# A change to a kernel

A Trainium2 kernel in raw Bass. Each change is traced through the code before it is run; then its result is given, and at the end why.

## The inputs

From the reference program:

~~~python
D_MODEL = 1024
BATCH = 1
SEQ = 512
DEPTH = 1
DEC_BATCH = 8
DEC_SEQ = 1
PAST_LEN = 1024
PAGE_SIZE = 128
POOL_WIDTH = 256
POOL_WINDOWS = (2, 4, 8, 16)
POOL_GROUPS = len(POOL_WINDOWS)
POOL_GROUP_DIM = POOL_WIDTH // POOL_GROUPS
POOL_BUF = max(POOL_WINDOWS) - 1
ATTN_HEADS = 6
HEAD_DIM = 64
ATTN_WIDTH = ATTN_HEADS * HEAD_DIM
DILATED = ((128, 1), (512, 4), (2048, 16))
ATTN_REACH = max(w for w, _ in DILATED)
ATTN_BLOCK = 128
CONV_WIDTH = D_MODEL - POOL_WIDTH - ATTN_WIDTH
CONV_KERNEL = 31
CONV_BUF = CONV_KERNEL - 1
MIX_WIDTH = POOL_WIDTH + ATTN_WIDTH + CONV_WIDTH
IN_PROJ_WIDTH = POOL_WIDTH + 3 * ATTN_WIDTH + 2 * CONV_WIDTH
N_EXPERTS = 32
TOP_K = 4
D_EXPERT = D_MODEL
SWIGLU_ALPHA = 1.702
SWIGLU_LIMIT = 7.0
MOE_BLOCK = 128
DEEPNORM_ALPHA = (2 * DEPTH) ** 0.25
DEEPNORM_BETA = (8 * DEPTH) ** -0.25
LN_EPS = 1e-5
kernel_name = "hymba_pool_dilated_conformer_moe_step"
~~~

The reference program's inputs, by name, type and shape:

~~~text
x_prompt: float32 [1, 512, 1024]
x_sample: float32 [8, 1, 1024]
state_pool: float32 [1, 8, 15, 256]
state_conv: float32 [1, 8, 30, 384]
cache_attn_k: float32 [1, 8, 1024, 6, 64]
cache_attn_v: float32 [1, 8, 1024, 6, 64]
w_in: float32 [1, 1024, 2176]
pool_w: float32 [1, 4, 64, 64]
pool_scale: float32 [1, 256]
conv_w: float32 [1, 31, 384]
conv_b: float32 [1, 384]
conv_ln_g: float32 [1, 384]
conv_ln_b: float32 [1, 384]
w_o: float32 [1, 1024, 1024]
ln1_g: float32 [1, 1024]
ln1_b: float32 [1, 1024]
router_w: float32 [1, 1024, 32]
router_b: float32 [1, 32]
expert_w_in: float32 [1, 32, 1024, 2048]
expert_b_in: float32 [1, 32, 2048]
expert_w_out: float32 [1, 32, 1024, 1024]
expert_b_out: float32 [1, 32, 1024]
ln2_g: float32 [1, 1024]
ln2_b: float32 [1, 1024]
~~~

## The kernel

This version passes the check below. Parts that the changes do not touch are left out, as marked.

~~~python
import math
from contextlib import ExitStack
import numpy as np
import concourse.bass as bass
from concourse import mybir
F32 = mybir.dt.float32
BF16 = mybir.dt.bfloat16
F16 = mybir.dt.float16
I32 = mybir.dt.int32
U32 = mybir.dt.uint32
ALU = mybir.AluOpType
ACT = mybir.ActivationFunctionType
AX = mybir.AxisListType
P = 128
D = 1024
KT = D // P
SEQ = 512
NS = 8
R = SEQ + NS
HALF = R // 2
NT = SEQ // P
POOLW, ATTW, CONVW = 256, 384, 384
# ... lines 23 to 30 left out
NE, TOPK = 32, 4
FF = 1024
FT = FF // P
ALPHA_N = 2.0 ** 0.25
EPS = 1e-5
SW_ALPHA, SW_LIMIT = 1.702, 7.0
MASKED = -1e30
FEW = P // 2
GS = 32
NQ = 4
QC = D // NQ
JG = 5
JR = JG * GS
MAXR = -(-R // GS)
# ... lines 45 to 53 stand in the diff
def _columns(widths):
    at, out = 0, {}
    for name, w in widths:
        out[name] = (at, at + w)
        at += w
    return out, at
CONST, NCONST = _columns([
    ("ident", P), ("tri", P), ("ones", P), ("mean", P), ("invw", 2), ("cnt", 2 * PBUF), ("wmask", 2 * PBUF),
    ("spread", NH * NS), ("headof", NH), ("sbias", 2 * P + 1), ("gather", NS),
    ("diag", NH * NS), ("quarter", 1), ("part", NT + 1), ("tile0", NT + 1), ("exp", NE),
    ("over", MAXN), ("job", 1), ("step", MAXR - 1), ("id32", GS), ("tie", NE), ("tie1", 1), ("place", NE)])
# ... lines 65 to 76 left out
def constants():
# ... lines 78 to 84 left out
    put("tri", (p[:, None] < p[None, :]))
# ... lines 86 to 97 left out
    put("gather", b[:, None] == np.arange(NS))
    hb = np.arange(NH * NS)
    put("diag", (h[:, None] == hb // NS) & (b[:, None] == hb % NS))
    put("quarter", p[:, None] // GS)
    put("part", np.tile(NQ * p[:, None], (1, NT + 1)))
    put("tile0", np.tile(NQ * P * np.arange(NT + 1), (P, 1)))
    put("exp", np.tile(np.arange(NE), (P, 1)))
    put("over", np.tile(JR * np.arange(MAXN), (P, 1)))
    put("job", p[:, None])
    put("step", np.tile(GS * np.arange(1, MAXR), (P, 1)))
# ... lines 108 to 111 left out
    put("id32", (p[:, None] % GS == np.arange(GS)) & (p[:, None] < 3 * NE))
    return c
def empty_lists():
    return np.tile(np.array([NQ * PAD0, 0.0], np.float32), (GS, NE * MAXQ, 1))
# ... lines 116 to 125 left out
class Chain:
    def __init__(self, eng, sem, base=0):
        self.eng, self.sem, self.base, self.n = eng, sem, base, 0
    def mark(self, ins):
        self.n += 1
        ins.then_inc(self.sem, 1)
        return self.n
    def wait(self, n=None):
        self.eng.wait_ge(self.sem, self.base + (self.n if n is None else n))
    def do(self, ins):
        self.mark(ins)
        self.wait()
def layer(nc, xT, x_prompt, x_sample, pool_prefix, conv_prefix, state_pool, state_conv, cache_k, cache_v,
# ... lines 139 to 141 left out
    x1_dram = nc.dram_tensor("x1_rows", [R, D], F32).ap()
    acc_dram = nc.dram_tensor("acc_rows", [R, D], F32).ap()
    lists_dram = nc.dram_tensor("list_rows", [GS, NE * MAXQ, 2], F32).ap()
    with ExitStack() as outer:
        def keep(name, shape, dt=F32):
            return outer.enter_context(nc.sbuf_tensor(name, shape, dt))
        def sem(name):
            return outer.enter_context(nc.semaphore(name))
        ring = keep("ring", [P, UNITS, 2048])
# ... lines 151 to 157 stand in the diff
            return cst[0:rows, lo:hi]
        unit_in = [sem(f"unit_in{u}") for u in range(UNITS)]
        lists_in = sem("lists_in")
        def load_unit(eng, e, j):
            src = e_in[bass.ds(e, 1), j] if j < KT else e_out[bass.ds(e, 1), j - KT]
            eng.dma_start(ring[:, j], src.rearrange("o p n -> p (o n)")).then_inc(unit_in[j], 16)
        first_block(nc, locals())
        moe_block(nc, locals())
def first_block(nc, o):
    xT, x_prompt, x_sample, w_in, w_o, cache_k, cache_v, state_pool, state_conv = (
        o[k] for k in "xT x_prompt x_sample w_in w_o cache_k cache_v state_pool state_conv".split())
    ring, lists, lists_in, jobs, count, brow, C, load_unit = (
        o[k] for k in "ring lists lists_in jobs count brow C load_unit".split())
    x1_dram, acc_dram, lists_dram = o["x1_dram"], o["acc_dram"], o["lists_dram"]
    flat = ring[:, :, :].rearrange("p c n -> p (c n)")
    win = flat[:, 0:KT * PROJ]
    ATTN_IN = POOLW + 3 * ATTW
    wtile = win.rearrange("p (t k n) -> p t k n", k=KT, n=P)
    def tiles_of(lo, hi):
        first = (lo - ATTN_IN) // P if lo >= ATTN_IN else (2 * CONVW + lo) // P
        return slice(first, first + (hi - lo) // P)
# ... lines 179 to 183 left out
    assert pt0 <= KT * 2 * CONVW
    pt = flat[:, pt0:pt0 + 2 * NT * SEQ].rearrange("p (u j q) -> p u j q", u=2, j=NT)
    wo0 = pt0 + 2 * NT * SEQ
    wo = flat[:, wo0:wo0 + KT * D].rearrange("p (k n) -> p k n", k=KT)
    kc0 = 6 * 4096 - NS * 2 * ATTW
    assert wo0 + KT * D <= kc0 and KT * PROJ <= kc0
    kc = flat[:, kc0:].rearrange("p (b t f) -> p b t f", b=NS, t=2)
    vc = kc
    with ExitStack() as ctx:
        def sb(name, shape, dt=F32):
            return ctx.enter_context(nc.sbuf_tensor(name, shape, dt))
        def bsem(name):
            return ctx.enter_context(nc.semaphore(name))
        xt = sb("xt", [P, KT, R])
        late = xt[:, :, :].rearrange("p k r -> p (k r)")
        l1g, l1b = late[:, 0:D], late[:, D:2 * D]
        x1t = late[:, 2 * D:4 * D].rearrange("p (u k r) -> p u k r", u=2, k=KT)
        mix = sb("mix", [P, KT, R])
# ... lines 202 to 213 left out
        x1 = conv[:, 0:2 * D].rearrange("p (u n) -> p u n", u=2)
        bout = conv[0:NE, 2 * D:3 * D]
        accs = [conv[:, 3 * D:4 * D], qT[:, :, :].rearrange("p i r -> p (i r)")[:, 0:D]]
        xtok = sb("xtok", [P, 2, D])
        ktok = xtok[:, 0, 0:2 * ATTW].rearrange("p (u f) -> p u f", u=2)
        ksam, qsam = xtok[0:NS, 1, 0:ATTW], xtok[0:NS, 1, ATTW:2 * ATTW]
        chan = sb("chan_sb", [P, NCHAN])
        pw = sb("pw", [P, 2, P])
        ppre = sb("ppre", [P, 2, NS, PBUF])
        cpre = sb("cpre", [P, 3, NS, CBUF])
        rw = sb("rw", [P, KT, NE])
        rb = sb("rb", [1, NE])
        st = sb("st", [NS + CBUF, POOLW + CONVW])
        ssc = up[:, 1, 2 * P:2 * P + 2 * NH * NS].rearrange("p (t c) -> p t c", t=2)
# ... lines 228 to 234 stand in the diff
        beats = late[0:NE, 2 * D + 28 * NE:2 * D + 29 * NE]
        own = late[0:NE, 2 * D + 29 * NE:2 * D + 29 * NE + 4]
        jw = late[0:1, 2 * D + 30 * NE:2 * D + 30 * NE + NWORD]
        btok = xtok[:, :, :].rearrange("p u n -> p (u n)")
        col48 = sb("col48", [NH * NS, 8])
        ps48 = sb("ps48", [P, 2, NH * NS])
        dg48 = sb("dg48", [NH * NS, NH * NS])
        dnew = sb("dnew", [NS, NH, NS])
        sn = sb("sn", [NS, NH])
# ... lines 244 to 263 left out
        spots = sb("spots", [P, NT + 1, TOPK], I32)
# ... lines 265 to 273 left out
        bT = [ctx.enter_context(nc.psum_tensor(f"bT{i}", [P, 512], F32)) for i in range(2)]
# ... lines 275 to 322 left out
        g_ready = bsem("gates_ready")
# ... lines 324 to 335 left out
        fields_ready = bsem("fields_ready")
# ... lines 337 to 352 left out
        def _(sp):
# ... lines 354 to 407 left out
            sp.dma_start(bout, o["e_bout"][0]).then_inc(ld["bout"], 16)
            stepped(sp, "pv2")
            sp.wait_ge(exp_done, nsteps)
            sp.wait_ge(normed, nsteps)
            for j in range(4):
                load_unit(sp, 0, j)
            stepped(sp, f"wo{NT}")
            for j in range(4, UNITS):
                load_unit(sp, 0, j)
# ... lines 417 to 424 stand in the diff
            nc.gpsimd.memset(u[:, :, 0:CBUF], 0.0).then_inc(zeroed, 1)
            nc.gpsimd.memset(up[:, :, 0:PBUF], 0.0).then_inc(zeroed, 1)
            nc.gpsimd.memset(memb[:, :, :], 0.0).then_inc(zeroed, 1)
            nc.gpsimd.memset(gates[:, :, :], 0.0).then_inc(zeroed, 1)
            nc.gpsimd.memset(chosen4[:, :, :], 0.0).then_inc(zeroed, 1)
            for part in range(3):
                gp.dma_start(btok[part * NE:(part + 1) * NE], o["e_brow"]).then_inc(ld["brow"], 16)
            gp.wait_ge(zeroed, 5)
            sp_ch = Chain(gp, split)
            sp_ch.do(nc.gpsimd.memset(brow[:, :, :, :], 0.0))
            gp.wait_ge(ld["brow"], 48)
            by_quarter = lambda lo, hi: btok[lo:hi].rearrange("p (a c n) -> p c a n", a=2, c=NQ)
            def keep_high(lo, hi):
                for c in range(NQ):
                    sp_ch.mark(nc.gpsimd.tensor_copy(brow[lo:hi, c], by_quarter(lo, hi)[:, c]))
                sp_ch.wait()
            def take_off(lo, hi):
                for c in range(NQ):
# ... lines 443 to 451 left out
            gp.sem_inc(brow_ready, 1)
            def load_rows(i):
                src = x_prompt[0, i * P:(i + 1) * P] if i < NT else x_sample[:, 0]
                gp.dma_start(xtok[0:rows(i), i % 2], src).then_inc(ld[f"xr{i % 2}"], 16)
            def list_rows(i):
                gp.wait_ge(placed_in_lists, i + 1)
                if i == 0:
                    gp.wait_ge(copied, 48)
                for k in range(TOPK):
                    nc.gpsimd.indirect_dma_start(
                        out=lists_dram.rearrange("s q c -> (s q) c"),
                        out_offset=bass.IndirectOffsetOnAxis(ap=spots[0:rows(i), i, k:k + 1], axis=0),
                        in_=pairs[0:rows(i), i, k], in_offset=None,
                        bounds_check=GS * NE * MAXQ - 1, oob_is_err=False).then_inc(listed, 16)
            for n in range(nsteps):
                gp.wait_ge(s_recip, n + 1)
                w = (n % NT + 1) * P
                if n == NS + 2:
                    gp.wait_ge(k_stored[0], 48)
                    gp.wait_ge(k_stored[1], 32)
                    gp.wait_ge(sn_done, 1)
# ... lines 473 to 476 left out
            gp.wait_ge(conv_out, 1)
            gp.wait_ge(ld["l1"], 32)
            for i in range(NT):
                m = rows(i)
                gp.wait_ge(x_scaled, i + 1)
# ... lines 482 to 489 left out
        def _(a):
# ... lines 491 to 494 left out
            a.dma_start(lists_dram, o["lists0"]).then_inc(copied, 16)
# ... lines 496 to 502 left out
            def evac(name, dst, src, scale=1.0, func=ACT.Copy):
# ... lines 504 to 516 left out
            nc.scalar.activation(st[0:PBUF + NS, 0:POOLW], bank("states")[0:PBUF + NS, 0, 0:POOLW], ACT.Copy
# ... lines 518 to 540 left out
            for n in range(nsteps + 4):
# ... lines 542 to 553 left out
                if n >= 4:
# ... lines 555 to 562 left out
                    nc.scalar.activation(pt[:, h % 2, 0:i + 1, i * P:(i + 1) * P],
                                         bT[m % 2][:, 0:(i + 1) * P].rearrange("p (j q) -> p j q", q=P),
                                         ACT.Copy).then_inc(pt_done, 1)
# ... lines 566 to 571 left out
            nc.scalar.activation(ps48[:, :, :], bank("probs")[:, 0, 0:2 * NH * NS].rearrange("p (t c) -> p t c", t=2),
                                 ACT.Copy).then_inc(act, 1)
# ... lines 574 to 583 left out
            def gates_turned(i):
                a.wait_ge(gT_done, i + 1)
                nc.scalar.activation(gT[:, 0:rows(i)], bS[1][0:NE, 0:rows(i)], ACT.Copy).then_inc(gT_ready, 1)
            for i in range(NT + 1):
# ... lines 588 to 590 left out
                for q in range(2):
                    a.wait_ge(x1T_done, 2 * i + q + 1)
                    nc.scalar.activation(x1t[:, i % 2, 4 * q:4 * q + 4, 0:m],
                                         bT[q][:, 0:4 * m].rearrange("p (k r) -> p k r", k=4), ACT.Copy
                                         ).then_inc(x1T_ready, 1)
                if i == 2:
                    a.wait_ge(sy_done, 3)
                    sy = bS[1][:, SY0:SY0 + 3 * 2 * NS].rearrange("p (g b j) -> p g b j", g=3, j=2)
                    nc.scalar.activation(mix[0:HD, 2:5, SEQ:R], sy[0:HD, :, :, 0], ACT.Copy).then_inc(act, 1)
                    nc.scalar.activation(mix[HD:P, 2:5, SEQ:R], sy[HD:P, :, :, 1], ACT.Copy).then_inc(sy_read, 1)
# ... lines 601 to 617 left out
        def _(pe):
# ... lines 619 to 622 left out
            def project(name, lo, waits):
# ... lines 624 to 626 left out
                for h in range(2):
                    if name == "gate0":
                        pe.wait_ge(ld["xt2" if h else "xt"], 16)
                    for k in range(KT):
                        mm = nc.tensor.matmul(b[:, h, 0:HALF], wtile[:, tiles_of(lo, lo + P).start, k],
                                              xt[:, k, h * HALF:(h + 1) * HALF], start=k == 0, stop=k == KT - 1)
# ... lines 633 to 681 left out
            def project_v(i):
                b = begin(f"v{i}")
                for k in range(KT):
                    mm = nc.tensor.matmul(b[0:rows(i), 0, 0:ATTW], xt[:, k, i * P:i * P + rows(i)],
                                          wtile[:, tiles_of(POOLW + 2 * ATTW, POOLW + 3 * ATTW), k],
                                          start=k == 0, stop=k == KT - 1)
# ... lines 688 to 693 left out
            def spread_query(s):
                b = begin(f"qb{s}")
                nc.tensor.matmul(b[:, 0, 0:ATTW], C("ident", NS)[:, s:s + 1].broadcast_to([NS, P]), qsam, start=True, stop=True
# ... lines 697 to 712 left out
            def sample_probs():
# ... lines 714 to 718 left out
                nc.tensor.matmul(b[0:NS, 1, 0:NH * NS], C("gather", NH * NS), dg48[:, :], start=True, stop=True
# ... lines 720 to 743 left out
            def turn(n):
# ... lines 745 to 748 left out
                for j in range(i + 1):
                    mm = nc.tensor.transpose(bT[n % 2][:, j * P:(j + 1) * P], pr[:, n % 3, j * P:(j + 1) * P],
# ... lines 751 to 772 left out
            def out_proj(i):
                b = begin(f"wo{i}")
                if i < NT:
                    for h in range(2):
                        for k in range(KT):
                            mm = nc.tensor.matmul(b[:, h], mix[:, k, i * P:(i + 1) * P],
                                                  wo[:, k, h * 512:(h + 1) * 512], start=k == 0, stop=k == KT - 1)
                else:
                    for k in range(KT):
                        for h in range(2):
                            mm = nc.tensor.matmul(b[h * FEW:h * FEW + NS, h], mix[:, k, SEQ:R],
                                                  wo[:, k, h * 512:(h + 1) * 512], start=k == 0, stop=k == KT - 1)
                mm.then_inc(pe_step, 1)
            def router(i):
                m = rows(i)
                pe.wait_ge(x1_ready, i + 1)
                for q in range(2):
                    if i >= 1:
                        pe.wait_ge(x1T_ready, 2 * i - 1 + q)
                    for k in range(4):
                        mm = nc.tensor.transpose(bT[q][:, k * m:(k + 1) * m], x1[0:m, i % 2, (4 * q + k) * P:(4 * q + k + 1) * P],
# ... lines 794 to 801 left out
                for k in range(KT):
                    if k % 4 == 0:
                        pe.wait_ge(x1T_ready, 2 * i + k // 4 + 1)
                    mm = nc.tensor.matmul(bS[0][0:m, 0:NE], x1t[:, i % 2, k, 0:m], rw[:, k], start=False,
                                          stop=k == KT - 1)
# ... lines 807 to 815 left out
            def expert_bias(i):
                m = rows(i)
                pe.wait_ge(g_ready, i + 1)
# ... lines 819 to 850 left out
                mm = nc.tensor.matmul(bS[0][0:NE, (NT + 3) * NE:(NT + 3) * NE + 1], memb[0:rows(j), j],
                                      trib[0:rows(j), 1, 0:1], start=j == 0, stop=j == NT)
            mm.then_inc(counted, 1)
            pe.wait_ge(placed_ready, 1)
            nc.tensor.matmul(bS[0][:, (NT + 4) * NE:(NT + 6) * NE], C("ones", NE),
                             placed.rearrange("p k e -> p (k e)"), start=True, stop=True).then_inc(ordered, 1)
            for i in (NT - 1, NT):
                expert_bias(i)
            pe.wait_ge(fields_ready, 1)
# ... lines 860 to 865 stand in the diff
            V = nc.vector
            ch = Chain(d, dve)
            d.wait_ge(zeroed, 5)
            def glu(i):
                stepped(d, f"a{i}")
                emptied(d, f"gate{i}")
                V.tensor_tensor(halves(u[:, i, CBUF:]), bank(f"a{i}")[:, :, 0:HALF], halves(sig[:, i]), ALU.mult
                                ).then_inc(freed(f"a{i}"), 1)
            def conv_taps(i, lo, hi):
# ... lines 875 to 898 left out
            for i in range(3):
                ch.mark(V.tensor_tensor(pre[:, i], cpre[:, i], taps[:, i, 0:CBUF].unsqueeze(1).broadcast_to([P, NS, CBUF]),
# ... lines 901 to 907 left out
            for i in range(3):
                ins = V.tensor_scalar(cy[:, i, SEQ:R], conv8[:, i], chn("cb")[:, i:i + 1], None, ALU.add)
                (ch.mark(ins) if i < 2 else ins.then_inc(conv_done, 1))
            emptied(d, "pool1")
            ch.do(V.tensor_tensor(scr[:, :, 0:SEQ], up[:, :, PBUF:PBUF + SEQ], up[:, :, PBUF - 1:PBUF - 1 + SEQ], ALU.add))
            def double(lo, i, src, dst, w):
                p = slice(lo, P)
# ... lines 915 to 931 left out
            for i in range(2):
                ch.mark(V.tensor_tensor(pre[:, i], ppre[:, i], wm[:, i].unsqueeze(1).broadcast_to([P, NS, PBUF]), ALU.mult))
# ... lines 934 to 936 left out
            for i in range(2):
                ins = V.scalar_tensor_tensor(scr2[:, i, SEQ:R], pool8[:, i], C("invw")[:, i:i + 1],
                                             up[:, i, PBUF + SEQ:], ALU.mult, ALU.subtract)
                (ch.mark(ins) if i == 0 else ins.then_inc(pool_d, 1))
            stepped(d, "mean")
            d.wait_ge(conv_done, 1)
            for i in range(3):
                ins = V.tensor_tensor(halves(cy[:, i]), halves(cy[:, i]), bank("mean")[:, :, 0:HALF], ALU.subtract)
                (ch.mark(ins) if i < 2 else ins.then_inc(freed("mean"), 1))
# ... lines 946 to 948 left out
            def sample_scores(s):
# ... lines 950 to 952 left out
                ins = V.tensor_tensor(prod, kc[:, s], bank(f"qb{s}")[:, 0, 0:ATTW].unsqueeze(1).broadcast_to([P, 2, ATTW]),
                                      ALU.mult)
                ins.then_inc(freed(f"qb{s}"), 1)
# ... lines 956 to 970 left out
            for i in range(3):
                ins = V.tensor_tensor(mix[:, 5 + i], cy[:, i], sig[:, i], ALU.mult)
                (ch.mark(ins) if i < 2 else ins.then_inc(conv_out, 1))
# ... lines 974 to 1000 left out
            for n in range(nsteps + 1):
                if n < NS:
                    ins = sample_scores(n)
                    ins.then_inc(scored, 1) if n == NS - 1 else ch.mark(ins)
# ... lines 1005 to 1060 left out
            def route(i):
# ... lines 1062 to 1069 left out
                ch.do(V.tensor_tensor(oh4[0:m], C("exp", m).unsqueeze(1).broadcast_to([m, TOPK, NE]),
                                      chosen4[0:m, i].unsqueeze(2).broadcast_to([m, TOPK, NE]), ALU.is_equal))
# ... lines 1072 to 1077 left out
                ch.do(V.tensor_tensor(og4[0:m], oh4[0:m], pairs[0:m, i, :, 1].unsqueeze(2).broadcast_to([m, TOPK, NE]),
                                      ALU.mult))
                V.tensor_reduce(gates[0:m, i], og4[0:m].rearrange("p k e -> p e k"), AX.X, ALU.add
                                ).then_inc(g_ready, 1)
            def place_in_lists(lo, hi):
                n, first = hi - lo, (lo + 1) % 2
                two = slice(first, first + n)
# ... lines 1085 to 1088 left out
                for i in range(lo, hi):
                    V.tensor_tensor(ranked[:, i - lo], oh2[:, first + i - lo],
                                    ranks[:, i - lo].unsqueeze(1).broadcast_to([P, TOPK, NE]), ALU.mult
# ... lines 1092 to 1095 left out
                ch.do(V.tensor_tensor(past[:, 0:n * TOPK],
                                      C("step").unsqueeze(1).broadcast_to([P, n * TOPK, MAXR - 1]),
                                      flat4(rank4[:, 0:n]).unsqueeze(2).broadcast_to([P, n * TOPK, MAXR - 1]), ALU.is_le))
                ch.mark(V.scalar_tensor_tensor(flat4(spot[:, 0:n]), flat4(rank4[:, 0:n]), float(GS),
                                               flat4(chosen4[:, lo:hi]), ALU.mult, ALU.add))
                ch.do(V.tensor_reduce(flat4(wraps[:, 0:n]), past[:, 0:n * TOPK], AX.X, ALU.add))
                ch.do(V.tensor_scalar(flat4(wraps[:, 0:n]), flat4(wraps[:, 0:n]), 1.0 - GS * NE * MAXQ, None, ALU.mult))
                V.scalar_tensor_tensor(flat4(spots[:, lo:hi]), flat4(spot[:, 0:n]), float(MAXQ), flat4(wraps[:, 0:n]),
# ... lines 1104 to 1115 left out
            ch.mark(V.tensor_tensor(pairs[:, :, :, 0], C("part").unsqueeze(2).broadcast_to([P, NT + 1, TOPK]),
                                    C("tile0").unsqueeze(2).broadcast_to([P, NT + 1, TOPK]), ALU.add))
            V.tensor_copy(trib[:, 0], C("tri")).then_inc(bf_ready, 1)
            V.tensor_copy(trib[:, 1], C("ones")).then_inc(bf_ready, 1)
            def job_table():
# ... lines 1121 to 1124 left out
                ch.mark(V.scalar_tensor_tensor(key, bS[0][0:NE, (NT + 2) * NE:(NT + 3) * NE], float(NE), C("tie", NE),
                                               ALU.mult, ALU.add))
                ch.mark(V.tensor_copy(own[:, 2:3], column))
                ch.do(V.scalar_tensor_tensor(mine, column, float(NE), C("tie1", NE), ALU.mult, ALU.add))
# ... lines 1129 to 1136 left out
                ch.do(V.tensor_tensor(above, row(COUNT).unsqueeze(2).broadcast_to([P, NE, MAXN]),
                                      C("over").unsqueeze(1).broadcast_to([P, NE, MAXN]), ALU.is_gt))
                ch.do(V.tensor_reduce(row(SUM), above, AX.X, ALU.add))
                ch.do(V.tensor_scalar(row(SUM), row(SUM), 1.0, None, ALU.max))
                a, b, w = SUM, SUM2, 1
                while w < NE:
                    ch.mark(V.tensor_copy(tab[:, b, 0:w], tab[:, a, 0:w]))
                    ch.do(V.tensor_tensor(tab[:, b, w:], tab[:, a, w:], tab[:, a, 0:NE - w], ALU.add))
                    a, b, w = b, a, 2 * w
                ch.mark(V.tensor_copy(count[:, :], tab[0:1, a, NE - 1:NE]))
                ch.do(V.tensor_scalar(row(PASSED), row(a), C("job"), None, ALU.is_le))
# ... lines 1148 to 1153 stand in the diff
                ch.mark(V.tensor_tensor(row(EXPERT), row(HERE), row(EXPERT), ALU.mult))
                ch.mark(V.tensor_scalar(fields[:, 2:3], fields[:, 5:6], float(MAXN - 1), None, ALU.min))
                ch.do(V.tensor_tensor(row(HERE), row(HERE), row(COUNT), ALU.mult))
                ch.mark(V.tensor_reduce(fields[:, 1:2], row(EXPERT), AX.X, ALU.add))
                ch.do(V.tensor_reduce(fields[:, 6:7], row(HERE), AX.X, ALU.add))
                ch.do(V.scalar_tensor_tensor(fields[:, 5:6], fields[:, 2:3], -float(JR), fields[:, 6:7],
# ... lines 1160 to 1173 stand in the diff
                by3 = size[:, 0:3 * (NWORD + 1)].rearrange("p (w i) -> p w i", i=3)
                word = jw[:, 0:NWORD]
                ch.do(V.scalar_tensor_tensor(word, by3[:, 1:, 0], 8.0, by3[:, 0:NWORD, 2], ALU.mult, ALU.add))
# ... lines 1177 to 1183 stand in the diff
            for i in range(NT + 1):
                route(i)
                if i < NT - 1:
                    place_in_lists(i, i + 1)
                    acc_start(i)
                    ln1(i + 2)
            place_in_lists(NT - 1, NT + 1)
            d.wait_ge(counted, 1)
            job_table()
# ... lines 1193 to 1195 left out
            ch.wait()
def moe_block(nc, o):
    ring, lists, lists_in, brow, jobs, count, C, sem, load_unit, unit_in = (
        o[k] for k in "ring lists lists_in brow jobs count C sem load_unit unit_in".split())
    x1_dram, acc_dram = o["x1_dram"], o["acc_dram"]
    x1_quarters = x1_dram.rearrange("r (c n) -> (r c) n", n=QC)
    acc_quarters = acc_dram.rearrange("r (c n) -> (r c) n", n=QC)
    with ExitStack() as ctx:
        def sb(name, shape, dt=F32):
# ... lines 1205 to 1214 stand in the diff
        chosen = sb("chosen", [P, GS], BF16)
        idx4 = sb("idx4", [P, AHEAD, JG], I32)
        gate4 = sb("gate4", [P, AHEAD, JG])
        l2g = sb("l2g", [P, D])
        l2b = sb("l2b", [P, D])
        fin = sb("fin", [P, NT + 1, D])
        zeros = sb("zeros", [P, 1], BF16)
        bn2 = sb("bn2", [P, 2, 2, 6])
        mv2 = sb("mv2", [P, NT + 1, 5])
        pu = ctx.enter_context(nc.psum_tensor("pu", [P, JG, 2, QC], F32))
        rest = ctx.enter_context(nc.psum_tensor("rest", [P, 3, 512], F32))
        flat = rest[:, :, :].rearrange("p b n -> p (b n)")
        py = flat[:, 0:JG * QC].rearrange("p (j n) -> p j n", n=QC)
        up_done = bsem("up_done")
        down_done = bsem("down_done")
        pu_read = bsem("pu_read")
        g_ready = bsem("gate_in_sbuf")
        sig_done = bsem("sigmoid_done")
        h_ready = bsem("hidden_ready")
        hid_ready = bsem("hidden_turned")
        chosen_ready = bsem("chosen_ready")
        named = bsem("named")
        gathered = bsem("gathered")
        turned = bsem("rows_turned")
        y_done = bsem("y_done")
        y_free = bsem("y_free")
        scattered = bsem("scattered")
        gathers = bsem("gathers_begun")
        xq_zero = bsem("xq_zero")
# ... lines 1244 to 1258 left out
        def job_count(eng):
            return eng.value_load(count[0:1, 0:1], min_val=NE, max_val=MAXJ)
        block = ctx.enter_context(nc.Block())
        @block.sync
        def _(sp):
            def expert_of(b):
                return sp.value_load(jobs[0:1, 3, bass.ds(b, 1)], min_val=0, max_val=NE - 1)
            first = expert_of(1)
            for k in range(KT):
                sp.wait_ge(up_done, k + 1)
# ... lines 1269 to 1271 left out
            last = job_count(sp)
            with sp.Fori(1, MAXJ) as u:
                with sp.If(u + 1 < last):
                    e = expert_of(u + 1)
                    for k in range(KT):
                        sp.wait_ge(up_done, KT * u + k + 1)
                        load_unit(sp, e, k)
                with sp.Else():
                    sp.nop()
# ... lines 1281 to 1287 stand in the diff
            sp.wait_ge(sums_done, 1)
            for i in (0, 2, 4):
                load_sums(sp, i)
            for i in range(NT + 1):
                sp.wait_ge(y_ready, i + 1)
                dst = o["y_prompt"][0, i * P:(i + 1) * P] if i < NT else o["y_sample"][:, 0]
                sp.dma_start(dst, fin[0:rows(i), i]).then_inc(y_out, 16)
# ... lines 1295 to 1340 stand in the diff
                gp.wait_ge(scaled2, i + 1)
                nc.gpsimd.tensor_tensor(fin[0:m, i], fin[0:m, i], l2b[0:m], ALU.add).then_inc(y_ready, 1)
        @block.tensor
        def _(pe):
            def quarter(c):
                return slice(c * GS, (c + 1) * GS)
            def each_group(groups, f, j=0):
                if j + 1 < JG:
                    with pe.If(groups > j + 1):
                        each_group(groups, f, j + 1)
                return f(j)
            def up(groups, step):
                def bias(j):
                    for c in range(NQ):
                        nc.tensor.matmul(pu[quarter(c), j], chosen[:, :], brow[:, c],
                                         start=True, stop=False, skip_group_check=True)
                def unit(k, j):
                    w = ring[:, k].rearrange("p (a n) -> p a n", a=2)
                    for c in range(NQ):
                        mm = nc.tensor.matmul(pu[quarter(c), j], xgT[:, j, k], w[:, :, c * QC:(c + 1) * QC],
                                              start=False, stop=k == KT - 1, skip_group_check=True)
                    return mm
                each_group(groups, bias)
                for k in range(KT):
                    pe.wait_ge(unit_in[k], 16 * step)
                    each_group(groups, lambda j: unit(k, j)).then_inc(up_done, 1)
            def down(groups, step):
                def unit(q, j):
                    w = ring[:, KT + q].rearrange("p (f n) -> p f n", f=2)
                    for f in range(2):
                        for c in range(NQ):
                            mm = nc.tensor.matmul(py[quarter(c), j], hid[:, j, 2 * q + f],
                                                  w[:, f, c * QC:(c + 1) * QC],
                                                  start=False, stop=q == FT // 2 - 1 and f == 1, skip_group_check=True)
# ... lines 1375 to 1378 left out
                for q in range(FT // 2):
                    pe.wait_ge(unit_in[KT + q], 16 * step - 16)
                    each_group(groups, lambda j: unit(q, j)).then_inc(down_done, 1)
            last = job_count(pe)
            with pe.Fori(0, NWORD) as w:
                word = pe.value_load(jobs[0:1, 0, bass.ds(w, 1)], min_val=0, max_val=8 ** 4 - 1)
                with pe.Fori(0, 3) as i:
                    step = 3 * w + i + 1
                    sizes = word >> (3 * i)
                    with pe.If(step <= last):
                        pe.wait_ge(turned, step)
                        pe.wait_ge(chosen_ready, step)
                        pe.wait_ge(pu_read, step)
                        up((sizes >> 3) & 7, step)
                    with pe.Else():
                        pe.nop()
                    with pe.If(step > 1):
                        with pe.If(step <= last + 1):
                            pe.wait_ge(hid_ready, step)
                            pe.wait_ge(y_done, step)
                            down(sizes & 7, step)
                        with pe.Else():
                            pe.nop()
                    with pe.Else():
                        pe.nop()
        @block.scalar
        def _(a):
            def sigmoid(u):
                a.wait_ge(g_ready, u + 1)
# ... lines 1408 to 1417 stand in the diff
            sigmoid(0)
            last = job_count(a)
            with a.Fori(1, MAXJ) as u:
                with a.If(u < last):
                    sigmoid(u)
                    results(u - 1)
                with a.Else():
                    a.nop()
            results(last - 1)
# ... lines 1427 to 1439 left out
                                         scale=mv2[0:m, i - 1, 2:3]).then_inc(normed2, 1)
        @block.vector
        def _(d):
            V = nc.vector
            ch = Chain(d, dve)
            def choose(e):
                V.tensor_copy(chosen[:, :], C("id32")[:, bass.ds(e, 1)].broadcast_to([P, GS])).then_inc(chosen_ready, 1)
            def name_rows(at, u, block):
                at_job = bass.ds(block * JG, JG)
# ... lines 1449 to 1497 stand in the diff
                m = rows(i)
                d.wait_ge(acc_in[i], 16)
                for h in range(2):
                    fc.mark(V.bn_stats(bn2[0:m, i % 2, h], fin[0:m, i, h * 512:(h + 1) * 512]))
                fc.wait()
                fc.do(V.bn_aggr(mv2[0:m, i, 0:2], bn2[0:m, i % 2].rearrange("p h s -> p (h s)")))
                V.tensor_scalar(mv2[0:m, i, 1:2], mv2[0:m, i, 1:2], EPS, None, ALU.add).then_inc(var2, 1)
            def shift(i):
# ... lines 1506 to 1521 left out
_OUTS = [(1, SEQ, D), (NS, 1, D), (1, 1, PBUF, POOLW), (1, 1, CBUF, CONVW), (1, 1, SEQ, NH, HD), (1, 1, SEQ, NH, HD),
         (1, NS, PBUF, POOLW), (1, NS, CBUF, CONVW), (1, NS, 1, NH, HD), (1, NS, 1, NH, HD)]
def lay_out(inputs):
# ... lines 1525 to 1534 left out
    return {
        "xT": tiles(x.T, KT),
# ... lines 1537 to 1541 left out
        "w_in": tiles(g["w_in"][0], KT).reshape(P, KT, PROJ // P, P).swapaxes(1, 2), "pool_w": blocks, "chan": np.concatenate(per_channel, 1), "w_o": g["w_o"],
        "ln1_g": g["ln1_g"][0], "ln1_b": g["ln1_b"][0],
        "router_w": tiles(g["router_w"][0], KT), "router_b": g["router_b"],
        "e_in": np.ascontiguousarray(np.swapaxes(g["expert_w_in"][0].reshape(NE, NQ, KT, GS, 2 * FF), 1, 2)
                                     ).reshape(NE, KT, P, 2 * FF), "e_brow": g["expert_b_in"][0],
        "e_out": np.ascontiguousarray(np.transpose(g["expert_w_out"][0].reshape(NE, NQ, FT // 2, 2, GS, D),
                                                   (0, 2, 1, 4, 3, 5))).reshape(NE, FT // 2, P, 2 * D),
# ... lines 1549 to 1566 left out
~~~

## The check

Each version is built for the chip and then run in the instruction-level simulator with its race detector on. The run must end, and the outputs must be finite and agree with the reference within bounds. A version can fail by a data race, a semaphore race, a deadlock, NaN or inf, wrong values, a read of memory that it has not written, or a refusal by the build. The simulator fills memory that was never written with NaN and refuses most reads of bytes that still belong to an earlier tile.

## Change 1, to the kernel above

~~~diff
--- before.py
+++ after.py
@@ -45,9 +45,9 @@
 MAXN = -(-R // JR)
 MAXQ = JG * MAXN
 MAXJ = NE + (TOPK * R - NE) // JR
-NJT = MAXJ + 4
+NJT = MAXJ + 8
 NWORD = -(-(MAXJ + 1) // 3)
-AHEAD = 4
+AHEAD = 6
 UNITS = 12
 PAD0 = R + 4
 ORDER = (0, 30, 10, 9, 15, 11, 22, 1, 25, 21, 24, 7, 18, 5, 17, 14, 23, 2, 28, 19, 4, 16, 12, 26, 8, 20, 3, 27, 6, 29, 13, 31)
@@ -151,7 +151,7 @@
         cst = keep("cst", [P, NCONST])
         lists = keep("lists", [P, NE * MAXQ, 2])
         brow = keep("brow", [P, NQ, 2, QC], BF16)
-        jobs = keep("jobs", [1, 4, NJT], I32)
+        jobs = keep("jobs", [1, 6, NJT], I32)
         count = keep("job_count", [1, 1], I32)
         def C(name, rows=P):
             lo, hi = CONST[name]
@@ -228,7 +228,7 @@
         s48 = sb("s48", [NH * NS, 2 * P + 1])
         tab = late[:, 2 * D:2 * D + 12 * NE].rearrange("p (k e) -> p k e", e=NE)
         above = late[:, 3 * D:3 * D + NE * MAXN].rearrange("p (e t) -> p e t", t=MAXN)
-        fields = late[:, 2 * D + 12 * NE:2 * D + 12 * NE + 8]
+        fields = late[:, 2 * D + 12 * NE:2 * D + 12 * NE + 9]
         more = late[:, 2 * D + 13 * NE:2 * D + 13 * NE + JG - 1]
         jf = late[0:1, 2 * D + 14 * NE:2 * D + 14 * NE + 3 * P].rearrange("p (k b) -> p k b", k=3)
         placed = late[0:NE, 2 * D + 26 * NE:2 * D + 28 * NE].rearrange("p (k e) -> p k e", e=NE)
@@ -417,8 +417,7 @@
             sp.wait_ge(stored, 16 * (NT + 1 + 4))
             sp.wait_ge(copied, 48)
             sp.wait_ge(listed, 16 * TOPK * (NT + 1))
-            for c in range(NQ):
-                sp.dma_start(lists[c * GS:(c + 1) * GS], lists_dram).then_inc(lists_in, 16)
+            sp.dma_start(lists[:, :, :], lists_dram.unsqueeze(0).broadcast_to([NQ, GS, NE * MAXQ, 2])).then_inc(lists_in, 16)
         @block.gpsimd
         def _(gp):
             ch = Chain(gp, pool)
@@ -860,6 +859,7 @@
             for k in range(3):
                 mm = nc.tensor.matmul(bT[0][0:1, k * P:(k + 1) * P], fields[:, k:k + 1], C("ident"),
                                       start=True, stop=True)
+            mm = nc.tensor.matmul(bT[0][0:1, 3 * P:4 * P], fields[:, 0:1], C("tri"), start=True, stop=True)
             mm.then_inc(fields_turned, 1)
         @block.vector
         def _(d):
@@ -1148,6 +1148,7 @@
                 ch.mark(V.tensor_reduce(fields[:, 3:4], row(PASSED), AX.X, ALU.add))
                 ch.do(V.tensor_tensor(row(BASE), row(PASSED), row(a), ALU.mult))
                 ch.mark(V.tensor_reduce(fields[:, 4:5], row(BASE), AX.X, ALU.max))
+                ch.mark(V.tensor_scalar(fields[:, 8:9], fields[:, 3:4], float(NE), None, ALU.is_lt))
                 ch.do(V.tensor_scalar(fields[:, 7:8], fields[:, 3:4], float(NE - 1), None, ALU.min))
                 ch.mark(V.tensor_tensor(fields[:, 5:6], C("job"), fields[:, 4:5], ALU.subtract))
                 ch.do(V.tensor_scalar(row(HERE), C("exp"), fields[:, 7:8], None, ALU.is_equal))
@@ -1160,14 +1161,17 @@
                                              ALU.mult, ALU.add))
                 ch.do(V.tensor_scalar(more, C("step")[:, 0:JG - 1], fields[:, 5:6], None, ALU.is_lt))
                 ch.do(V.tensor_reduce(fields[:, 3:4], more, AX.X, ALU.add))
-                V.tensor_scalar(fields[:, 0:1], fields[:, 3:4], 1.0, None, ALU.add).then_inc(fields_ready, 1)
+                V.tensor_scalar(fields[:, 0:1], fields[:, 3:4], 1.0, fields[:, 8:9], ALU.add, ALU.mult
+                                ).then_inc(fields_ready, 1)
             def job_rows():
+                ch.do(V.memset(jobs[:, :, :], 0))
                 d.wait_ge(fields_turned, 1)
+                ch.mark(V.tensor_copy(jobs[:, 4, :], bT[0][0:1, 3 * P:3 * P + NJT]))
+                ch.mark(V.tensor_copy(jobs[:, 5, :], bT[0][0:1, 0:NJT]))
                 ch.mark(V.memset(jf[:, 0, 0:1], 0.0))
                 ch.mark(V.tensor_copy(jf[:, 0, 1:P], bT[0][0:1, 0:P - 1]))
                 ch.do(V.tensor_copy(jf[:, 1:3], bT[0][0:1, P:3 * P].rearrange("p (k b) -> p k b", k=2)))
                 size, exp, nth = (jf[:, k] for k in range(3))
-                ch.mark(V.memset(jobs[:, :, :], 0))
                 ch.do(V.scalar_tensor_tensor(nth, exp, float(MAXN), nth, ALU.mult, ALU.add))
                 ch.mark(V.tensor_copy(jobs[:, 2, :], nth[:, 0:NJT]))
                 ch.mark(V.tensor_copy(jobs[:, 3, :], exp[:, 0:NJT]))
@@ -1177,7 +1181,7 @@
                 ch.do(V.scalar_tensor_tensor(word, word, 8.0, by3[:, 0:NWORD, 1], ALU.mult, ALU.add))
                 ch.mark(V.scalar_tensor_tensor(jobs[:, 0, 0:NWORD], word, 8.0, by3[:, 0:NWORD, 0],
                                                ALU.mult, ALU.add))
-                ch.mark(V.scalar_tensor_tensor(jobs[:, 1, 0:NJT], exp[:, 1:NJT + 1], float(NE * MAXN), nth[:, 2:NJT + 2],
+                ch.mark(V.scalar_tensor_tensor(jobs[:, 1, 0:NJT], exp[:, 1:NJT + 1], float(NE * MAXN), nth[:, 3:NJT + 3],
                                                ALU.mult, ALU.add))
             ln1(0)
             ln1(1)
@@ -1205,10 +1209,10 @@
             return ctx.enter_context(nc.sbuf_tensor(name, shape, dt))
         def bsem(name):
             return ctx.enter_context(nc.semaphore(name))
-        xq = sb("xq", [P, JG, QC])
+        xq = sb("xq", [P, 2, JG, QC])
         xgT = sb("xgT", [P, JG, KT, GS])
         hid = sb("hid", [P, JG, FT, GS])
-        y = sb("y", [P, JG, QC])
+        y = sb("y", [P, 2, JG, QC])
         gg = sb("gg", [P, JG, QC])
         uu = sb("uu", [P, JG, QC])
         ss = sb("ss", [P, JG, QC])
@@ -1281,7 +1285,7 @@
                 with sp.If(u < last):
                     e = expert_of(u)
                     for q in range(FT // 2):
-                        sp.wait_ge(down_done, FT // 2 * u + q + 1 - FT // 2)
+                        sp.wait_ge(down_done, FT // 2 * u + q + 1)
                         load_unit(sp, e, KT + q)
                 with sp.Else():
                     sp.nop()
@@ -1295,46 +1299,65 @@
             sp.wait_ge(y_out, 16 * (NT + 1))
         @block.gpsimd
         def _(gp):
-            nc.gpsimd.memset(xq[:, :, :], 0.0).then_inc(xq_zero, 1)
+            nc.gpsimd.memset(xq[:, :, :, :], 0.0).then_inc(xq_zero, 1)
             gp.wait_ge(xq_zero, 1)
-            def gather(c):
-                for j in range(JG):
+            def size_of(b):
+                return gp.value_load(jobs[0:1, 5, b], min_val=0, max_val=JG)
+            def before(b):
+                return gp.value_load(jobs[0:1, 4, b], min_val=1, max_val=JG * MAXJ)
+            def each_group(groups, f, j=0):
+                f(j)
+                if j + 1 < JG:
+                    with gp.If(groups > j + 1):
+                        each_group(groups, f, j + 1)
+            def gather(u, groups):
+                def rows_of(j):
                     nc.gpsimd.indirect_dma_start(
-                        out=xq[:, j], out_offset=None, in_=x1_quarters,
-                        in_offset=bass.IndirectOffsetOnAxis(ap=idx4[:, c, j:j + 1], axis=0),
+                        out=xq[:, u % 2, j], out_offset=None, in_=x1_quarters,
+                        in_offset=bass.IndirectOffsetOnAxis(ap=idx4[:, u % AHEAD, j:j + 1], axis=0),
                         bounds_check=NQ * R - 1, oob_is_err=False).then_inc(gathered, 16)
-            def scatter(c):
-                for j in range(JG):
+                each_group(groups, rows_of)
+            def scatter(u, groups):
+                def rows_of(j):
                     nc.gpsimd.indirect_dma_start(
-                        out=acc_quarters, out_offset=bass.IndirectOffsetOnAxis(ap=idx4[:, c, j:j + 1], axis=0),
-                        in_=y[:, j], in_offset=None, compute_op=ALU.add,
+                        out=acc_quarters, out_offset=bass.IndirectOffsetOnAxis(ap=idx4[:, u % AHEAD, j:j + 1], axis=0),
+                        in_=y[:, u % 2, j], in_offset=None, compute_op=ALU.add,
                         bounds_check=NQ * R - 1, oob_is_err=False).then_inc(scattered, 16)
-            gp.sem_inc(y_free, 2)
-            for u in range(3):
+                each_group(groups, rows_of)
+            gp.sem_inc(y_free, 3)
+            for u in range(4):
+                size = size_of(slice(u, u + 1))
                 gp.wait_ge(named, u + 1)
-                if u >= 1:
-                    gp.wait_ge(turned, u)
-                gather(u)
+                if u >= 2:
+                    gp.wait_ge(turned, u - 1)
+                gather(u, size)
+            size = size_of(slice(0, 1))
             gp.wait_ge(y_done, 3)
-            scatter(0)
+            scatter(0, size)
             last = job_count(gp)
-            with gp.Fori(0, MAXJ // AHEAD) as t:
+            with gp.Fori(0, -(-MAXJ // AHEAD)) as t:
                 for i in range(1, AHEAD + 1):
                     u = AHEAD * t + i
-                    with gp.If(u < last):
-                        gp.wait_ge(named, u + 3)
+                    with gp.If(u + 3 < last):
+                        size = size_of(bass.ds(u + 3, 1))
+                        gp.wait_ge(named, u + 4)
                         gp.wait_ge(turned, u + 2)
                         gp.sem_inc(gathers, 1)
-                        gather((i + 2) % AHEAD)
-                        gp.wait_ge(scattered, 16 * JG * u)
+                        gather(i + 3, size)
+                    with gp.Else():
+                        gp.nop()
+                    with gp.If(u < last):
+                        done, size = before(bass.ds(u, 1)), size_of(bass.ds(u, 1))
+                        gp.wait_ge(scattered, 16 * done)
                         gp.sem_inc(y_free, 1)
                         gp.wait_ge(y_done, u + 3)
                         gp.sem_inc(gathers, 1)
-                        scatter(i % AHEAD)
+                        scatter(i, size)
                     with gp.Else():
                         gp.nop()
-            gp.wait_ge(gathered, 16 * JG * (last + 2))
-            gp.wait_ge(scattered, 16 * JG * last)
+            done = before(bass.ds(last, 1))
+            gp.wait_ge(gathered, 16 * done)
+            gp.wait_ge(scattered, 16 * done)
             gp.sem_inc(sums_done, 1)
             for i in range(NT + 1):
                 m = rows(i)
@@ -1408,10 +1431,10 @@
                 nc.scalar.activation(ss[:, :, :], gg[:, :, :], ACT.Sigmoid, scale=SW_ALPHA).then_inc(sig_done, 1)
             def results(u):
                 a.wait_ge(y_free, u + 2)
-                a.wait_ge(down_done, FT // 2 * u + FT // 2)
+                a.wait_ge(down_done, FT // 2 * u + FT)
                 ring4 = gate4[:, :, :].rearrange("p q j -> p (q j)")
                 for j in range(JG):
-                    ins = nc.scalar.activation(y[:, j], py[:, j], ACT.Copy,
+                    ins = nc.scalar.activation(y[:, bass.ds(u % 2, 1), j].rearrange("p o n -> p (o n)"), py[:, j], ACT.Copy,
                                                scale=ring4[:, bass.ds((u % AHEAD) * JG + j, 1)])
                 ins.then_inc(y_done, 1)
             a.sem_inc(y_done, 2)
@@ -1449,49 +1472,56 @@
                 gate, idx = (t[:, bass.ds(u % AHEAD, 1)].rearrange("p o j -> p (o j)") for t in (gate4, idx4))
                 at.mark(V.tensor_copy(gate, lists[:, at_job, 1]))
                 V.tensor_scalar(idx, lists[:, at_job, 0], C("quarter"), None, ALU.add).then_inc(named, 1)
-            def turn_rows(u):
-                d.wait_ge(gathered, 16 * JG * (u + 1))
+            def through(b):
+                return d.value_load(jobs[0:1, 4, b], min_val=1, max_val=JG * MAXJ)
+            def turn_rows(half, groups):
+                d.wait_ge(gathered, 16 * groups)
                 V.transpose(xgT[:, :, :, :].rearrange("p j k s -> p (j k s)"),
-                            xq[:, :, :].rearrange("p j n -> p (j n)")).then_inc(turned, 1)
+                            xq[:, half].rearrange("p j n -> p (j n)")).then_inc(turned, 1)
             d.sem_inc(hid_ready, 1)
             d.sem_inc(pu_read, 1)
+            d.sem_inc(down_done, FT // 2)
             ch.mark(V.memset(zeros[:, :], 0.0))
             choose(0)
-            d.wait_ge(lists_in, 16 * NQ)
+            d.wait_ge(lists_in, 16)
             name_rows(ch, 0, 0)
-            second = d.value_load(jobs[0:1, 2, 1:2], min_val=0, max_val=NE * MAXN - 1)
-            name_rows(ch, 1, second)
+            for u in (1, 2):
+                name_rows(ch, u, d.value_load(jobs[0:1, 2, u:u + 1], min_val=0, max_val=NE * MAXN - 1))
             ch.mark(V.memset(pu[:, :, :, :], 0.0))
             ch.mark(V.memset(py, 0.0))
-            turn_rows(0)
+            turn_rows(0, through(slice(1, 2)))
             ch.wait()
             base, per_job = ch.n, 2
             last = job_count(d)
-            with d.Fori(0, MAXJ) as u:
-                with d.If(u < last):
-                    at = Chain(d, dve, base + per_job * u)
-                    packed = d.value_load(jobs[0:1, 1, bass.ds(u, 1)], min_val=0, max_val=NE * NE * MAXN - 1)
-                    e = (packed >> 7) & (NE - 1)
-                    d.wait_ge(y_free, u + 1)
-                    name_rows(at, u + 2, packed & (NE * MAXN - 1))
-                    d.wait_ge(up_done, KT * u + KT)
-                    V.tensor_scalar(gg[:, :, :], pu[:, :, 0], SW_LIMIT, None, ALU.min).then_inc(g_ready, 1)
-                    d.wait_ge(hid_ready, u + 1)
-                    V.tensor_scalar(uu[:, :, :], pu[:, :, 1], SW_LIMIT, -SW_LIMIT, ALU.min, ALU.max).then_inc(pu_read, 1)
-                    choose(e)
-                    turn_rows(u + 1)
-                    d.wait_ge(pu_read, u + 2)
-                    d.wait_ge(g_ready, u + 1)
-                    at.do(V.scalar_tensor_tensor(uu[:, :, :], uu[:, :, :], 1.0, gg[:, :, :], ALU.add, ALU.mult))
-                    d.wait_ge(sig_done, u + 1)
-                    V.tensor_tensor(uu[:, :, :], uu[:, :, :], ss[:, :, :], ALU.mult).then_inc(h_ready, 1)
-                    d.wait_ge(h_ready, u + 1)
-                    d.wait_ge(y_done, u + 2)
-                    V.transpose(hid[:, :, :, :].rearrange("p j f s -> p (j f s)"),
-                                uu[:, :, :].rearrange("p j n -> p (j n)")).then_inc(hid_ready, 1)
-                    assert at.n == per_job, at.n
-                with d.Else():
-                    d.nop()
+            with d.Fori(0, MAXJ // 2) as t:
+                for half in range(2):
+                    u = 2 * t + half
+                    with d.If(u < last):
+                        at = Chain(d, dve, base + per_job * u)
+                        packed = d.value_load(jobs[0:1, 1, bass.ds(u, 1)], min_val=0, max_val=NE * NE * MAXN - 1)
+                        e = (packed >> 7) & (NE - 1)
+                        groups = through(bass.ds(u + 2, 1))
+                        d.wait_ge(up_done, KT * u + KT)
+                        V.tensor_scalar(gg[:, :, :], pu[:, :, 0], SW_LIMIT, None, ALU.min).then_inc(g_ready, 1)
+                        d.wait_ge(hid_ready, u + 1)
+                        V.tensor_scalar(uu[:, :, :], pu[:, :, 1], SW_LIMIT, -SW_LIMIT, ALU.min, ALU.max
+                                        ).then_inc(pu_read, 1)
+                        choose(e)
+                        turn_rows(1 - half, groups)
+                        d.wait_ge(y_free, u + 1)
+                        name_rows(at, u + 3, packed & (NE * MAXN - 1))
+                        d.wait_ge(pu_read, u + 2)
+                        d.wait_ge(g_ready, u + 1)
+                        at.do(V.scalar_tensor_tensor(uu[:, :, :], uu[:, :, :], 1.0, gg[:, :, :], ALU.add, ALU.mult))
+                        d.wait_ge(sig_done, u + 1)
+                        V.tensor_tensor(uu[:, :, :], uu[:, :, :], ss[:, :, :], ALU.mult).then_inc(h_ready, 1)
+                        d.wait_ge(h_ready, u + 1)
+                        d.wait_ge(down_done, FT // 2 * u + FT // 2)
+                        V.transpose(hid[:, :, :, :].rearrange("p j f s -> p (j f s)"),
+                                    uu[:, :, :].rearrange("p j n -> p (j n)")).then_inc(hid_ready, 1)
+                        assert at.n == per_job, at.n
+                    with d.Else():
+                        d.nop()
             fc = Chain(d, sem("ln2_chain"))
             d.wait_ge(ln2_in, 32)
             def moments(i):
~~~

### Trace

1. The hunks, in order:
 - Constants: NJT becomes MAXJ+8 and AHEAD becomes 6.
 - `jobs` grows to 6 rows.
 - `fields` gets a ninth column.
 - The four loads of `lists` become one broadcast DMA (`lists_in` 64 -> 16).
 - A fourth matmul into bT[0], columns 384:512, uses `tri`.
 - `job_table` builds column 8 and multiplies size by it.
 - `job_rows` fills rows 4 and 5, moves the memset, and uses `nth[:, 3:NJT+3]`.
 - `xq` and `y` get two halves.
 - SP waits one job more on `down_done`.
 - GpSimd issues only the used groups and starts gathers earlier.
 - ScalarE's `results` moves its `down_done` threshold and writes `y[u % 2]`.
 - VectorE adds `sem_inc(down_done, 4)`, names three jobs ahead, turns by half, and waits for `down_done` before writing `hid`.

2. Numbers: R=520, JR=160, MAXN=4, MAXQ=20, MAXJ=32+2048//160=44, NJT=52, NWORD=15. `nth[:, 3:55]` fits in 128. `fields` ends at 12*NE+9, below `more` at 13*NE. The largest table index read is 45 (`through` at u=43), below 52. These ranges hold.

3. Row 4: `fields[:, 0:1]` against `tri` (p<m) gives the groups in jobs before m. Row 5 is each job's own size. Column 8 is 1 while passed experts < NE, and is taken from column 3 after a `do`, before `more` overwrites column 3. Jobs past the last have size 0, so row 4 stays flat there. The matmul's `start=True` clears bits in bank bT[0] but not data, as the Trainium skill's PSUM page states, so the three earlier rows survive. The memset of `jobs` now completes before the copies. Sound.

4. Space: 10,240 bytes per partition are added for `xq` and `y`. The large moe tensors are ring 98,304, lists 5,120, brow 4,096, xq and y 20,480, xgT and hid 10,240, gg/uu/ss 15,360, l2g/l2b 8,192, fin 20,480. With about 4.4 KiB of constants this is near 187,000 bytes, well under about 208 KiB.

5. Broadcast load: the source is [4, 32, 640, 2] and the destination [128, 640, 2]. The element counts agree (163,840), and the destination's partition is dim 0 alone. Whether the builder accepts unequal ranks is not shown. The value is right: partition 32c+s gets row s. One DMA and a wait for 16 agree.

6. `down_done`: does VectorE's increment of 4 mix with TensorE's? TensorE's first down waits `hid_ready` 2, which VectorE raises after its `sem_inc`. Thresholds: SP at u=1, q=0 waits 5 (unit 0 of job 0). ScalarE `results(0)` waits 8 (job 0 whole). VectorE at u=0 waits 4, and at u=1 waits 8, so `hid` is overwritten only after down(0). Middle trip u=20: 84 = 4+4*20, so job 19 is done. Ordered.

7. `y` and naming slots. `y_free` starts at 3, and GpSimd trip k adds one after `scattered >= 16*before(k)`, so at value 3+k scatters 0..k-1 have landed. `results(u)` waits u+2, so scatters to u-2 have landed and half u%2 is free. VectorE names u+3 after u+1, so scatters to u-3 have landed, and slot (u+3)%6=(u-3)%6 is free. `gate4` of u-3 was read before its scatter was allowed. At `scattered` waits every scatter issued is counted in full, since `scatter(u)` comes later. Closed.

8. Progress: GpSimd trip 1 needs `named` 5 and `turned` 3, both from VectorE u=1, which needs `y_free` 2. VectorE u=3 needs `y_free` 4, given in GpSimd trip 1. GpSimd trip k needs VectorE u=k, which needs `y_free` k+1 from trip k-2. At the end `turn_rows(last)` waits for `through(last+1)`, equal to the total, and all gathers up to last-1 have been issued by `u + 3 < last`. The loop covers u to 48, enough for 43. No cycle.

9. `xq` halves: `gather(u+3)` waits `turned >= u+2`, so jobs 0..u+1 have been turned, and half (u+3)%2=(u+1)%2 is free. AHEAD=6 keeps `i + 3` in parity. Unused groups hold zeros or old finite rows. The write-after-read side closes.

10. The read side: can `gathered` be met by another job's increments? Before the change, gather u waited `turned >= u`, so all earlier gathers had been awaited and the target was every increment issued. Now `if u >= 2: gp.wait_ge(turned, u - 1)` lets gather(0) and gather(1) go out with only `named` between them. VectorE names jobs 0, 1 and 2 first and then calls `turn_rows(0, through(slice(1, 2)))`, which waits `gathered >= 16*size(0)`.

11. Suppose size(0)=1 and size(1)=1. The wait is for 16 while 32 increments may be in flight. Gather(0) can have posted 12 and gather(1) 4. The Trainium skill's DMA page says of two DMAs in flight on one semaphore that the count can pass before the earlier one has landed, because the later one's engine completions fill it; it asks for one semaphore per in-flight slot. It also says that nothing orders DMAs across the 16 engines, so sharing the GpSimd queue is no closure.

12. Does any other wait cover it? In the steady state gather(u+3) needs only `turned` u+2, so gather(u+2) may be unfinished while VectorE waits for `through` of jobs up to u+2. `gp.sem_inc(gathers, 1)` is an increment only; no printed line waits on it. GpSimd waits on `gathered` only at the end. Nothing closes it, from the first job to nearly the last. The data consequence is `V.transpose` reading `xq[:, half]` while its gather may still write.

13. Ranking: the partial-count wait on `gathered` is structural and arises at `turn_rows(0)`. The unequal-rank load is only a possible refusal. The check most likely meets the semaphore fault first, as a wait that different gathers' increments can satisfy. A detector treating one queue's DMAs as completing in order would let the version pass; reporting the consequence at `xq` instead would call it a data race.

Verdict before the run: it fails with a semaphore race (chance of passing: 31 in 100).

### Result

The version failed with a semaphore race.

~~~text
SemaphoreRace: DVE (I-4610) waits for semaphore $214 gathered >= 32, which can be met by Pool (I-2647) (incremented it to 16), Pool (I-2652) (incremented it to 32) and also by Pool (I-2652) (incremented it to 32), Pool (I-2688) (incremented it to 48): on hardware the wait may pass after either.
~~~

## Trying a fix

Steps 10 to 12 found this: DVE (I-4610) at `turn_rows(0, ...)` waits for 32, so job 0 has two groups, I-2647 and I-2652; I-2688 is likely job 1's first. A repair needs one `gathered` per `xq` half, with targets summed over jobs of that half.

~~~diff
--- before.py
+++ after.py
@@ -62,5 +62,6 @@
     ("spread", NH * NS), ("headof", NH), ("sbias", 2 * P + 1), ("gather", NS),
     ("diag", NH * NS), ("quarter", 1), ("part", NT + 1), ("tile0", NT + 1), ("exp", NE),
-    ("over", MAXN), ("job", 1), ("step", MAXR - 1), ("id32", GS), ("tie", NE), ("tie1", 1), ("place", NE)])
+    ("over", MAXN), ("job", 1), ("step", MAXR - 1), ("id32", GS), ("tie", NE), ("tie1", 1), ("place", NE),
+    ("skip", NJT)])
 CHAN, NCHAN = _columns([("taps", 3 * TAPS), ("cb", 3), ("cg", 3), ("cbeta", 3), ("ps", 2)])
 def slopes():
@@ -111,4 +112,5 @@
     put("place", np.tile(ORDER, (P, 1)))
     put("id32", (p[:, None] % GS == np.arange(GS)) & (p[:, None] < 3 * NE))
+    put("skip", (p[:, None] < np.arange(NJT)) & (p[:, None] % 2 == np.arange(NJT) % 2))
     return c
 def empty_lists():
@@ -860,5 +862,5 @@
                 mm = nc.tensor.matmul(bT[0][0:1, k * P:(k + 1) * P], fields[:, k:k + 1], C("ident"),
                                       start=True, stop=True)
-            mm = nc.tensor.matmul(bT[0][0:1, 3 * P:4 * P], fields[:, 0:1], C("tri"), start=True, stop=True)
+            mm = nc.tensor.matmul(bT[0][0:1, 3 * P:3 * P + NJT], fields[:, 0:1], C("skip"), start=True, stop=True)
             mm.then_inc(fields_turned, 1)
         @block.vector
@@ -1239,5 +1241,5 @@
         chosen_ready = bsem("chosen_ready")
         named = bsem("named")
-        gathered = bsem("gathered")
+        gathered = [bsem(f"gathered{h}") for h in range(2)]
         turned = bsem("rows_turned")
         y_done = bsem("y_done")
@@ -1304,6 +1306,6 @@
             def size_of(b):
                 return gp.value_load(jobs[0:1, 5, b], min_val=0, max_val=JG)
-            def before(b):
-                return gp.value_load(jobs[0:1, 4, b], min_val=1, max_val=JG * MAXJ)
+            def same_half(b):
+                return gp.value_load(jobs[0:1, 4, b], min_val=0, max_val=JG * MAXJ)
             def each_group(groups, f, j=0):
                 f(j)
@@ -1316,5 +1318,5 @@
                         out=xq[:, u % 2, j], out_offset=None, in_=x1_quarters,
                         in_offset=bass.IndirectOffsetOnAxis(ap=idx4[:, u % AHEAD, j:j + 1], axis=0),
-                        bounds_check=NQ * R - 1, oob_is_err=False).then_inc(gathered, 16)
+                        bounds_check=NQ * R - 1, oob_is_err=False).then_inc(gathered[u % 2], 16)
                 each_group(groups, rows_of)
             def scatter(u, groups):
@@ -1348,5 +1350,6 @@
                         gp.nop()
                     with gp.If(u < last):
-                        done, size = before(bass.ds(u, 1)), size_of(bass.ds(u, 1))
+                        done = same_half(bass.ds(u, 1)) + same_half(bass.ds(u + 1, 1))
+                        size = size_of(bass.ds(u, 1))
                         gp.wait_ge(scattered, 16 * done)
                         gp.sem_inc(y_free, 1)
@@ -1356,7 +1359,9 @@
                     with gp.Else():
                         gp.nop()
-            done = before(bass.ds(last, 1))
-            gp.wait_ge(gathered, 16 * done)
-            gp.wait_ge(scattered, 16 * done)
+            assert NJT % 2 == 0 and NJT - 2 >= MAXJ
+            done = [same_half(slice(NJT - 2 + h, NJT - 1 + h)) for h in range(2)]
+            for h in range(2):
+                gp.wait_ge(gathered[h], 16 * done[h])
+            gp.wait_ge(scattered, 16 * (done[0] + done[1]))
             gp.sem_inc(sums_done, 1)
             for i in range(NT + 1):
@@ -1476,5 +1481,5 @@
                 return d.value_load(jobs[0:1, 4, b], min_val=1, max_val=JG * MAXJ)
             def turn_rows(half, groups):
-                d.wait_ge(gathered, 16 * groups)
+                d.wait_ge(gathered[half], 16 * groups)
                 V.transpose(xgT[:, :, :, :].rearrange("p j k s -> p (j k s)"),
                             xq[:, half].rearrange("p j n -> p (j n)")).then_inc(turned, 1)
@@ -1490,5 +1495,5 @@
             ch.mark(V.memset(pu[:, :, :, :], 0.0))
             ch.mark(V.memset(py, 0.0))
-            turn_rows(0, through(slice(1, 2)))
+            turn_rows(0, through(slice(2, 3)))
             ch.wait()
             base, per_job = ch.n, 2
@@ -1501,5 +1506,5 @@
                         packed = d.value_load(jobs[0:1, 1, bass.ds(u, 1)], min_val=0, max_val=NE * NE * MAXN - 1)
                         e = (packed >> 7) & (NE - 1)
-                        groups = through(bass.ds(u + 2, 1))
+                        groups = through(bass.ds(u + 3, 1))
                         d.wait_ge(up_done, KT * u + KT)
                         V.tensor_scalar(gg[:, :, :], pu[:, :, 0], SW_LIMIT, None, ALU.min).then_inc(g_ready, 1)
~~~

Job u+2 is gathered only after `turned` u+1, so each wait on `gathered[half]` counts every increment issued there. Row 4 sums earlier jobs of equal parity; entries u and u+1 together give the `scattered` target. Indices stay below 52. The constant adds 208 bytes per partition and one semaphore is new. Left-out constant loads, the sum of two loaded registers and a hidden later fault remain risks; a pass is likelier than not. Chance of passing: 77 in 100.

The patched version passed the check.

The run confirms that one `gathered` per `xq` half satisfies the check; it was not run on a chip. The patch cures the fault and keeps two jobs' gathers in flight; it gives up only the plain prefix in row 4. "A repair needs one `gathered` per `xq` half" is too strong: a full wait before each later gather would also do. The left-out `put` and constant loads worked as guessed.

## Why change 1 failed

The deciding rule is on the Trainium skill's DMA page: when two DMAs in flight share one semaphore, the later one's increments can fill the count before the earlier one has landed. That was seen on trn2 as stale partitions. A chip can therefore be harmed; this kernel's stale read was not run. Before the change, `if u >= 1: gp.wait_ge(turned, u)` and, in the loop, `turned >= u + 2` before gathering job u+2 kept one job's gathers in flight.

The trace in hindsight. Steps 10 to 12 decided it, and step 12 rightly extended the fault to the steady state. Step 10's reading of the protection before the change holds. Step 11's sizes were an example with a threshold of 16; the message shows the same mechanism at 32. The result settles step 5's doubt about unequal ranks, which had been left open: the build accepted the broadcast load. It also answers step 13's doubt whether the detector trusts queue order for these DMAs: it does not. Step 1's "SP waits one job more on `down_done`" is right only of the threshold: VectorE's added 4 offsets it, so SP still waits for the same unit of the same job, as step 6 counts. The closures in steps 6 to 9 are compatible with the patched version passing. Of step 3, the content of row 4 was replaced by sums over jobs of equal parity, so that run does not test the plain prefix.

To carry over. When a change issues a DMA earlier on a semaphore shared by successive transfers, check for each wait on it that every increment the wait does not count is ordered after that wait or after all the increments it counts, since a cumulative threshold does not tell whose increments filled it. Transfers that one wait counts together, such as the groups of one job here, may be in flight together.
